# A change to a kernel

A Trainium2 kernel in raw Bass. Each change is traced through the code before it is run; then its result is given, and at the end why.

## The inputs

From the reference program:

~~~python
D_MODEL = 1024
BATCH = 1
SEQ = 256
DEPTH = 2
HEAD_DIM = 64
BLOCK_Q = 128
ROPE_THETA = 10000.0
LN_EPS = 1e-5
N_SB_HEADS = D_MODEL // (2 * HEAD_DIM)
N_DSA_HEADS = D_MODEL // (2 * HEAD_DIM)
N_IDX_HEADS = 4
IDX_DIM = 64
DSA_TOPK_MAX = 256
N_DIFF_HEADS = D_MODEL // (2 * HEAD_DIM)
DIFF_DIM = HEAD_DIM
D_FF = ((-(-8 * D_MODEL // 3)) + 255) // 256 * 256
SB_W = N_SB_HEADS * HEAD_DIM
DSA_W = N_DSA_HEADS * HEAD_DIM
EVEN_SPLITS = (SB_W, SB_W, SB_W, DSA_W, HEAD_DIM, HEAD_DIM, N_IDX_HEADS * IDX_DIM, IDX_DIM, N_IDX_HEADS)
EVEN_IN = sum(EVEN_SPLITS)
EVEN_OUT = SB_W + DSA_W
DIFF_W = N_DIFF_HEADS * 2 * DIFF_DIM
N_EVEN = (DEPTH + 1) // 2
N_ODD = DEPTH // 2
ALPHA = (2 * DEPTH) ** 0.25
BETA = (8 * DEPTH) ** -0.25
F32 = jnp.float32
DEPTH_2 = 1
N_META = 16
HGRN_HEADS = 8
HGRN_EXPAND = 128
HGRN_FDIM = HGRN_HEADS * HGRN_EXPAND
HGRN_VDIM = D_MODEL
HGRN_HEAD_V = HGRN_VDIM // HGRN_HEADS
CONV_DIM = D_MODEL
CONV_WIDTH = 3
D_FF_2 = 2816
FFN_CONV_WIDTH = 3
def setup_inputs(seed=0):
    out = dict(first_inputs(seed))
    for name, value in second_inputs(seed + 1).items():
        if name != "x":
            out[name + "_2"] = value
    return out
def setup_inputs(seed=0):
    import zlib
    import numpy as np
    out = dict(_drawn_inputs(seed))
    spreads = {}
    factors = {'lam_q1': 187.456,
     'lam_k1': 36.576,
     'lam_q2': 8.0,
     'lam_k2': 8.0,
     'subln_g': 8.0,
     'lb_param_2': 8.0,
     'attn_norm_w_2': 2.86,
     'hgrn_norm_w_2': 31.603,
     'ffn_norm_w_2': 13.736,
     'ffn_conv_b_2': 20.764,
     'final_norm_w_2': 21.499}
    for name, (base, spread) in spreads.items():
        noise = np.random.default_rng([zlib.crc32(name.encode()), seed]).standard_normal(out[name].shape)
        drawn = base * np.exp(spread * noise) if base else spread * noise
        out[name] = jnp.asarray(drawn.astype(out[name].dtype))
    for name, factor in factors.items():
        out[name] = (out[name] * factor).astype(out[name].dtype)
    return out
~~~

## The kernel

This version passes the check below. Parts that the changes do not touch are left out, as marked.

~~~python
from contextlib import ExitStack
import math
import numpy as np
import concourse.bass as bass
from concourse import mybir
ACT = mybir.ActivationFunctionType
ALU = mybir.AluOpType
AX = mybir.AxisListType
F32 = mybir.dt.float32
F32R = mybir.dt.float32r
I32 = mybir.dt.int32
U32 = mybir.dt.uint32
D = 1024
S = 256
M0 = 16
L2 = M0 + S
LC = L2 + 2
FF = 2816
KD = 8
KF = 22
ALPHA = 4.0 ** 0.25
LAMBDA_INIT = 0.8 - 0.6 * math.exp(-0.3)
EPS1 = 1e-5
EPS2 = 1e-6
NEG = -3.0e38
TOPK = 64
IDX_SCALE = 0.125
BIG = -1.0e30
MAGIC = 1.5 * 2.0 ** 23
TWO_PI = 2.0 * math.pi
# ... lines 31 to 33 left out
SET_EXP = "natural_log_exp_and_others"
SET_SILU = "silu_and_others"
SET_SIG = "sigmoid_and_others"
TOK = slice(M0, L2)
TILES = (slice(0, 128), slice(128, 384))
K_ID, K_INV, K_SGN, K_ONE, K_TRI, K_LM, K_OWN, K_MSB, K_MC, K_END = 0, 128, 129, 130, 162, 290, 370, 402, 530, 658
V_BM, V_LMG, V_LMB, V_LFG, V_LFB, V_SUB, V_HG, V_C = 0, 96, 112, 128, 144, 160, 161, 162
V_LB, V_AN, V_CW, V_FN, V_FCW, V_FCB, V_END = 170, 186, 194, 218, 226, 292, 314
FIRST_MODS = 8
BY_VECTOR = {18, 19, *range(22, 38), 46, 47}
MODS = [(0, ch, s) for s in range(4) for ch in (1, 0)] + [(0, ch, s) for ch in (2, 4, 3, 5) for s in range(4)]
MODS += [(1, ch, s) for ch in (1, 0, 2, 4, 3, 5) for s in range(4)]
def constants():
# ... lines 47 to 56 left out
    c[:, K_OWN:K_OWN + 32] = np.tile(np.eye(32), (4, 1))
# ... lines 58 to 62 left out
    def __init__(self, handle):
        self.handle, self.n, self.due = handle, 0, {0: 0.0}
def due(*marks):
    return max(counter.due[n] for counter, n in marks)
def cols(ap):
    n = 1
    for s in ap.shape[1:]:
        n *= s
    return n
def psum(ap):
    return "PSUM" in str(ap.space).upper()
def columns(*scalars):
    return sum(isinstance(s, bass.AP) for s in scalars)
class Engine:
    LAG, WAKE = 0.13, 0.0
    def __init__(self, engine, handle):
        self.e, self.done, self.clock, self.last, self.mark = engine, Counter(handle), 0.0, None, None
    def wait_ge(self, counter, n):
        if n > 0:
            self.e.wait_ge(counter.handle, n)
            if counter.due[n] + self.WAKE > self.clock:
                self.clock = counter.due[n] + self.WAKE
        return self
    def queued(self, instruction, length):
        self.last, self.mark = instruction, None
        self.clock += length
        return self
    def inc(self, counter=None):
        if self.mark is None:
            counter = counter or self.done
            counter.n += 1
            counter.due[counter.n] = self.clock + self.LAG
            self.last.then_inc(counter.handle, 1)
            self.mark = counter, counter.n
        assert counter is None or counter is self.mark[0]
        return self.mark
    def settle(self):
        return self.wait_ge(*self.inc())
class Tensor(Engine):
    LAG, WAKE = 0.17, 0.07
    def mm(self, out, lhsT, rhs, start, stop, pos=None):
        kw = {} if pos is None else {"tile_position": pos}
        length = cols(out) / 2400.0 + 0.0015 if rhs.dtype == F32R else max(cols(out), cols(lhsT)) / (1200.0 if lhsT.shape[0] == 64 else 600.0) + 0.003
        return self.queued(self.e.matmul(out, lhsT, rhs, start=start, stop=stop, skip_group_check=True, **kw), length if pos is None else max(length * cols(lhsT) / 128, 0.048))
    def tr(self, out, in_, ident):
        return self.queued(self.e.transpose(out, in_, ident), 0.115)
class Scalar(Engine):
    def act(self, out, in_, func, bias=0.0, scale=1.0, accum=None):
        kw = {} if accum is None else {"accum_out": accum}
        if func != ACT.Copy:
            kw["bias"] = bias
        length = (0.05 if psum(in_) else 0.09) + cols(in_) / 1200.0 + 0.093 * (columns(bias, scale) + (accum is not None))
        return self.queued(self.e.activation(out, in_, func, scale=scale, **kw), length)
    def table(self, name):
        self.clock += 1.28
        self.e.preload_act_table_set(name)
class Vector(Engine):
    RATE, FAST = 960.0, 1920.0
    def one(self, out, in_):
        return 0.07 + cols(out) / (self.RATE if psum(in_) else self.FAST)
    def copy(self, out, in_):
        return self.queued(self.e.tensor_copy(out, in_), self.one(out, in_))
    def memset(self, ap, value):
        return self.queued(self.e.memset(ap, value), 0.01 + cols(ap) / self.FAST)
    def tt(self, out, a, b, op):
        return self.queued(self.e.tensor_tensor(out, a, b, op), 0.07 + cols(out) / self.RATE)
    def ts(self, out, a, s1, op0, s2=None, op1=None):
        length = self.one(out, a) + 0.06 * columns(s1, s2)
        if s2 is None:
            return self.queued(self.e.tensor_scalar(out, a, s1, None, op0), length)
        return self.queued(self.e.tensor_scalar(out, a, s1, s2, op0, op1), length)
    def stt(self, out, a, s, b, op0, op1):
        return self.queued(self.e.scalar_tensor_tensor(out, a, s, b, op0, op1), 0.07 + cols(out) / self.RATE + 0.06 * columns(s))
    def red(self, out, in_, op, negate=False):
        return self.queued(self.e.tensor_reduce(out, in_, AX.X, op, negate=negate), 0.07 + cols(in_) / self.RATE)
    def recip(self, out, in_):
        return self.queued(self.e.reciprocal(out, in_), 0.07 + cols(out) / self.RATE)
    def max8(self, out, in_):
        return self.queued(self.e.max(out, in_), 0.07 + cols(in_) / self.RATE)
    def strike(self, out, best, in_, value):
        return self.queued(self.e.match_replace(out, best, in_, value), 0.07 + cols(in_) / self.RATE)
    def where(self, out, mask, data):
        return self.queued(self.e.copy_predicated(out, mask, data), 0.07 + cols(out) / self.RATE)
class Loader(Vector):
    RATE, FAST = 410.0, 1100.0
    end = 0.0
    def dma(self, out, in_, counter):
        Loader.end = max(Loader.end, self.clock + 0.9) + out.shape[0] * cols(out) * 4 / 360.0e3
        counter.n += 16
        counter.due[counter.n] = Loader.end + 0.95
        self.e.dma_start(out, in_).then_inc(counter.handle, 16)
        return counter, counter.n
    def causal(self, ap):
        return self.queued(self.e.affine_select(ap, ap, [[-1, 128]], ALU.is_ge, NEG, 0, 1), 0.3)
class Track:
    def __init__(self, bits):
        self.bits, self.at, self.over = bits, 0.0, False
    def go(self, now):
        while not self.over and self.at <= now:
            at = next(self.bits, "over")
            if at == "over":
                self.over = True
            elif at is None:
                return
            else:
                self.at = at
class Plan:
    def __init__(self):
        self.slots, self.halves = [], []
    def slot(self, w, n0, n, k0=0, k=KD):
        self.slots.append((w.rearrange("(k p) n -> p k n", p=128)[:, k0:k0 + k, n0:n0 + n], k, n))
        return len(self.slots) - 1
    def use(self, *pairs):
        self.halves += pairs
    def whole(self, *slots):
        for s in slots:
            self.use((s, 0), (s, 1))
    def together(self, *slots):
        self.use(*[(s, h) for h in (0, 1) for s in slots])
def plan_weights(D_):
    p = Plan()
    W = D_["w_in_even"][0]
# ... lines 185 to 193 left out
    def out_small(w, order):
        s = [p.slot(w, 256 * g, 256) for g in range(4)]
        a, b = order
        p.use(*[(s[g], h) for g in range(3) for h in (a, b)], (s[3], 0), (s[3], 1))
        return s
    def ffn(l):
        gate, up = [], []
        for s in range(KF // 2):
            gate.append(p.slot(D_["w_gate"][l], 256 * s, 256))
            up.append(p.slot(D_["w_up"][l], 256 * s, 256))
            p.together(gate[s], up[s])
        down = [[p.slot(D_["w_down"][l], 256 * j, 256, k0, k) for k0, k in ((0, 8), (8, 8), (16, 6))] for j in range(4)]
        for d in down:
            p.whole(*d)
        return gate, up, down
    p.even_out = out_small(D_["w_out_even"][0], (0, 1))
    p.ffn0 = ffn(0)
    W = D_["w_in_odd"][0]
# ... lines 212 to 217 left out
    W = D_["w_in_2"][0]
    chunk = lambda c: [p.slot(W, c * D + 256 * s, 256) for s in range(4)]
    p.forget, p.value, p.query = chunk(1), chunk(2), chunk(0)
    p.together(*p.forget[:2])
# ... lines 222 to 245 left out
RAW, UNITS = 3, 8
def allocate(nc, ctx):
    m = Memory()
    def sb(name, shape, dt=F32, c=ctx):
        return c.enter_context(nc.sbuf_tensor(name, shape, dt))[:]
# ... lines 251 to 257 left out
    m.idR, m.msbR, m.mcR = (sb(n, [128, 128], F32R) for n in ("idR", "msbR", "mcR"))
    m.ones = sb("ones", [128, 4, 128])
    m.V = sb("V", [128, V_END])
    m.MOD = sb("MOD", [128, 96])
# ... lines 262 to 328 left out
    m.ps = [ctx.enter_context(nc.psum_tensor(f"ps{i}", [128, 512], F32))[:] for i in range(8)]
# ... lines 330 to 334 left out
def diag(ps):
    return ps.rearrange("p (b n) -> p b n", n=256)[:, :, 0:128]
def bc(ap, n):
    return ap.unsqueeze(1).to_broadcast([ap.shape[0], n, ap.shape[1]])
def pair(ap):
    return ap.rearrange("p (b n) -> p b n", b=2)
class Kernel:
    pass
def turn(k, idle=False):
    now = k.pe.clock
    for t in list(k.tracks):
        t.go(now)
        if t.over:
            k.tracks.remove(t)
    weights_ahead(k)
    needed = k.mods_queued < k.mods_soon
    if needed and k.quiet < 3 or idle and not k.summing and (needed or k.mods_queued not in BY_VECTOR):
        k.mods.go(now)
def pace(k, when):
    for _ in range(20000):
        at = when()
        if at is not None and at <= k.pe.clock:
            return
        before = k.pe.clock
        turn(k, True)
        if k.pe.clock == before:
            k.pe.clock += 0.05
    raise RuntimeError("the queues wait for each other")
def start(k, bits, first=False):
    t = Track(bits)
    k.tracks.insert(0 if first else len(k.tracks), t)
    return t
def free(k, *banks):
    return all(k.bank[b].n == k.uses[b] for b in banks)
def read_out(k, *banks):
    return due(*((k.bank[b], k.uses[b]) for b in banks))
def emptied(k, *banks):
    while not free(k, *banks):
        yield None
    yield read_out(k, *banks)
    if not free(k, *banks):
        yield from emptied(k, *banks)
def fill(k, *banks):
    assert free(k, *banks)
    for b in banks:
        k.pe.wait_ge(k.bank[b], k.uses[b])
        k.uses[b] += 1
def fill_next(k, *banks):
    pace(k, lambda: read_out(k, *banks) if free(k, *banks) else None)
    fill(k, *banks)
def step(k, slot):
    return 4 if k.plan.slots[slot][1] > 2 else 1
def load_slot(k):
    n = k.loads
    src, rows, width = k.plan.slots[n]
    r = n % RAW
    if n >= RAW:
        k.sp.wait_ge(*k.low[k.plan.last_half[n - RAW]])
    k.sp.dma(k.m.raw[r][:, 0:rows * width].rearrange("p (k n) -> p k n", k=rows), src, k.raw_in[r])
    k.loads += 1
def half_parts(k, n):
    m = k.m
    slot, h = k.plan.halves[n]
    _, rows, width = k.plan.slots[slot]
    k0 = h * step(k, slot)
    kk = min(rows, k0 + step(k, slot)) - k0
    return m.raw[slot % RAW][:, k0 * width:(k0 + kk) * width], m.hi[n % UNITS][:, 0:kk * width], m.lo[n % UNITS][:, 0:kk * width]
def split_high(k):
    n = len(k.high)
    slot, _ = k.plan.halves[n]
    raw, hi, _ = half_parts(k, n)
    k.act.wait_ge(k.raw_in[slot % RAW], 16 * (slot // RAW + 1))
    if n >= UNITS:
        k.act.wait_ge(*k.multiplied[n - UNITS])
    k.high[n] = k.act.act(hi, raw, ACT.Copy).inc()
def split_low(k):
    n = len(k.low)
    raw, hi, lo = half_parts(k, n)
    k.low[n] = k.dve.wait_ge(*k.high[n]).tt(lo, raw, hi.bitcast(F32), ALU.subtract).inc()
def weights_ahead(k):
    now, plan = k.pe.clock, k.plan
    load_first(k)
    while not k.first_loads and k.loads < len(plan.slots) and (k.loads < RAW or plan.last_half[k.loads - RAW] in k.low):
        load_slot(k)
    while len(k.low) < len(k.high) and due(k.high[len(k.low)]) <= max(now, k.dve.clock) + 0.1:
        split_low(k)
    while len(k.high) < len(plan.halves):
        n = len(k.high)
        slot, _ = plan.halves[n]
        if slot >= k.loads or (n >= UNITS and n - UNITS not in k.multiplied):
            return
        ready = due((k.raw_in[slot % RAW], 16 * (slot // RAW + 1)), *([k.multiplied[n - UNITS]] if n >= UNITS else []))
        if ready > now + 0.3:
            return
        if n - k.begun >= 2 and k.hold or n - k.begun >= 3 and max(k.act.clock, k.dve.clock) > now + 0.2:
            return
        if k.quiet and n - k.begun >= 4 - k.quiet:
            return
        split_high(k)
def spare(k):
    while len(k.low) - k.begun < (3, 3, 2, 1)[2 if k.hold and not k.quiet else k.quiet]:
        yield None
def half_of(k, slot, h):
    n = k.plan.number[slot, h]
    pace(k, lambda: due(k.high[n], k.low[n]) if n in k.low else None)
    k.begun = max(k.begun, n + 1)
    _, rows, width = k.plan.slots[slot]
    kk = min(rows, (h + 1) * step(k, slot)) - h * step(k, slot)
    view = lambda a: a[n % UNITS][:, 0:kk * width].rearrange("p (k n) -> p k n", k=kk)
    return n, view(k.m.hi), view(k.m.lo)
def multiply(k, jobs, ks, x, x0, xs, x_low, first, last, fresh=False, spent=(0, 1), read=None):
    pe = k.pe
    for n, i in enumerate(ks):
        pace(k, lambda: due(x_low[x0 + i]) if x_low[x0 + i] else None)
        if fresh:
            pe.wait_ge(*x_low[x0 + i])
        xh, xl = x[0][:, x0 + i, xs], x[1][:, x0 + i, xs]
        seen = {}
        for out, slot, c, opens in jobs:
            st = step(k, slot)
            number, hi, lo = half_of(k, slot, i // st)
            new = slot not in seen and (n == 0 or i % st == 0)
            seen[slot] = number
            if new:
                pe.wait_ge(*k.high[number])
            pe.mm(out, hi[:, i % st, c], xh, first and opens and n == 0, False)
            pe.mm(out, hi[:, i % st, c], xl, False, False)
            if new:
                pe.wait_ge(*k.low[number])
            pe.mm(out, lo[:, i % st, c], xh, False, last and i == ks[-1])
            turn(k)
        if read is not None:
            read[i] = pe.inc()
        for slot, number in seen.items():
            st = step(k, slot)
            if i // st in spent and (i == ks[-1] or ks[n + 1] // st != i // st):
                k.multiplied[number] = pe.inc()
    return pe.inc()
def blocks(k, banks, slot, xs, fresh=False):
    m = k.m
    n = xs.stop - xs.start
    shared = len(banks) == 1
    fill_next(k, *banks)
    jobs = [(m.ps[banks[0]][:, i * n:i * n + n] if shared else m.ps[banks[i]][:, 0:n], slot, slice(i * 128, i * 128 + 128), i == 0 or not shared) for i in range(2)]
    return multiply(k, jobs, range(KD), (m.hH, m.hL), 0, xs, k.h_low, True, True, fresh)
def rows(k, b, slot):
    m, pe = k.m, k.pe
    fill_next(k, b)
    for i in range(KD):
        number, hi, lo = half_of(k, slot, i // 4)
        for r in range(2):
            xs = slice(M0 + r * 128, M0 + r * 128 + 128)
            o = m.ps[b][:, r * 256:r * 256 + 256]
            if r == 0 and i % 4 == 0:
                pe.wait_ge(*k.high[number])
            pe.mm(o, m.hH[:, i, xs], hi[:, i % 4, :], i == 0 and r == 0, False)
            pe.mm(o, m.hL[:, i, xs], hi[:, i % 4, :], False, False)
            if r == 0 and i % 4 == 0:
                pe.wait_ge(*k.low[number])
            pe.mm(o, m.hH[:, i, xs], lo[:, i % 4, :], False, i == KD - 1)
            turn(k)
        if i % 4 == 3:
            k.multiplied[number] = pe.inc()
    return pe.inc()
def begin(k):
    pe, act, dve, pool, sp, m, D_ = k.pe, k.act, k.dve, k.pool, k.sp, k.m, k.D
    RV = m.RV
    vec = lambda a: a.rearrange("l (r p) -> (l r) p", p=128)
    pos_in = pool.dma(m.PI, D_["positions"].to_broadcast([128, S]), k.into["pos"])
    k.meta_in = pool.dma(m.MTR, D_["meta_tokens_2"], k.into["meta"])
    rows_ = [(2, 16 * i, vec(D_[n])) for i, n in enumerate(("ln_mix_g", "ln_mix_b", "ln_ffn_g", "ln_ffn_b"))]
    rows_ += [(2, 64, D_["subln_g"]), (2, 65, D_["hgrn_norm_w_2"])]
    rows_ += [(3, 0, vec(D_["lb_param_2"])), (3, 16, vec(D_["attn_norm_w_2"])),
              (3, 24, D_["conv_w_2"].rearrange("o l (r p) -> (o l r) p", p=128)), (3, 48, vec(D_["ffn_norm_w_2"]))]
    rows_ += [(4, 0, D_["ffn_conv_w_2"].rearrange("o l (r p) -> (o l r) p", p=128)), (4, 66, vec(D_["ffn_conv_b_2"]))]
    rows_ += [(5, i, D_[n]) for i, n in enumerate(("lam_q1", "lam_k1", "lam_q2", "lam_k2"))]
    for g, r, src in rows_:
        k.rows_in = pool.dma(RV[r:r + src.shape[0], g, 0:src.shape[1]], src, k.into["rows"])
    c_in = sp.dma(RV[0:8, 0, :], vec(D_["c"]), k.into["c"])
    ident_in = sp.dma(m.CST[:, 0:K_TRI], D_["cst"][:, 0:K_TRI], k.into["ident"])
    bm_in = sp.dma(RV[0:96, 1, :], vec(D_["b_mod"]), k.into["bm"])
    k.first_loads = list("mmxwwmmwwmmwwmmww")
    load_first(k)
    x_in = sp.dma(m.XR, D_["x"].rearrange("b (t p) d -> p (b t) d", p=128), k.into["x"])
    k.first_loads.pop(0)
    load_first(k)
    sp.dma(m.CST[:, K_TRI:K_MSB], D_["cst"][:, K_TRI:K_MSB], k.into["cst"])
    cst_in = sp.dma(m.MSK, D_["cst"][:, K_MSB:K_END], k.into["cst"])
    ident = m.CST[:, K_ID:K_ID + 128]
    dve.memset(m.ones[:, 0, :], 1.0 / D)
    dve.memset(m.ones[:, 1, :], 1.0 / 512)
    dve.memset(m.ones[:, 2, :], 1.0 / 128)
    dve.memset(m.ones[:, 3, :], -1.0)
    dve.memset(m.eps[:, 0:1], EPS1)
    k.ones_done = dve.memset(m.eps[:, 1:2], EPS2).inc()
    act.table(SET_SILU)
    fill(k, 4, 5, 6)
    c_turned = pe.wait_ge(*c_in).wait_ge(*ident_in).tr(m.ps[4][:, 0:8], RV[0:8, 0, :], ident[0:8, 0:8]).inc()
    silu = act.wait_ge(*c_turned).act(m.ST[:, 0:8], m.ps[4][:, 0:8], ACT.Silu).inc()
    k.silu_c = dve.wait_ge(*silu).copy(m.SC32, m.ST[:, 0:8].unsqueeze(2).to_broadcast([128, KD, 32])).inc()
    bm_turned = pe.wait_ge(*bm_in).tr(m.ps[5][:, 0:96], RV[0:96, 1, :], ident[0:96, 0:96]).inc()
    bm = dve.wait_ge(*bm_turned).copy(m.V[:, 0:96], m.ps[5][:, 0:96]).inc()
    dve.settle()
    for l in range(2):
        for ch in (1, 4):
            v = m.V[:, l * 48 + ch * 8:l * 48 + ch * 8 + 16]
            dve.ts(v, v, 1.0, ALU.add)
    k.b_mod = dve.inc()
    ang, turns, r = m.ANG
    inv, sgn = m.CST[:, K_INV:K_INV + 1], m.CST[:, K_SGN:K_SGN + 1]
    dve.wait_ge(*pos_in).wait_ge(*ident_in).copy(ang, m.PI).settle().ts(ang, ang, inv, ALU.mult)
    for out, turn_ in ((m.SIN, 0.0), (m.COS, 0.25)):
        dve.settle().ts(turns, ang, 1.0 / TWO_PI, ALU.mult, turn_, ALU.add)
        dve.settle().ts(turns, turns, MAGIC, ALU.add).settle().ts(turns, turns, -MAGIC, ALU.add)
        dve.settle()
        if out is m.COS:
            dve.wait_ge(*sine)
        dve.stt(r, turns, -C1, ang, ALU.mult, ALU.add)
        dve.settle().stt(r, turns, -C2, r, ALU.mult, ALU.add).settle().stt(r, turns, -C3, r, ALU.mult, ALU.add)
        dve.settle().ts(r, r, turn_ * TWO_PI, ALU.add, 3.1415925, ALU.min)
        angle = dve.settle().ts(r, r, -3.1415925, ALU.max).inc()
        sine = act.wait_ge(*angle).act(out, r, ACT.Sin, scale=sgn if out is m.SIN else 1.0).inc()
    k.rope_tables = sine
    pace(k, lambda: due(x_in))
    pe.wait_ge(*x_in)
    k.x_cols = [None] * KD
    def transpose(j2, b):
        for i in range(2):
            for t in range(2):
                at = i * S + t * 128
                pe.tr(m.ps[b][:, at:at + 128], m.XR[:, t, (2 * j2 + i) * 128:(2 * j2 + i + 1) * 128], ident)
        return pe.inc()
    for j2 in range(4):
# ... lines 568 to 572 left out
        turned = transpose(j2, b)
        k.x_cols[2 * j2] = k.x_cols[2 * j2 + 1] = act.wait_ge(*turned).act(m.LT[:, 512 * j2:512 * j2 + 512], m.ps[b], ACT.Copy).inc(k.bank[b])
    turn(k)
    def centred():
        yield k.pe.clock + 40.0
        mean = m.ST[:, 56:58]
        dve.wait_ge(*x_in).red(mean, m.XR, ALU.add).settle().ts(mean, mean, 1.0 / D, ALU.mult).settle()
        dve.wait_ge(*turned)
        for t in range(2):
            less = dve.ts(m.XR[:, t, :], m.XR[:, t, :], mean[:, t:t + 1], ALU.subtract).inc()
        while not k.q:
            yield None
        for j2 in range(4):
# ... lines 586 to 591 left out
            X = m.XA[:, 2 * j2:2 * j2 + 2, M0:]
            k.x[2 * j2] = k.x[2 * j2 + 1] = act.wait_ge(*columns_).act(X, pair(m.ps[b]), ACT.Copy, scale=ALPHA).inc(k.bank[b])
    k.q = {}
    start(k, centred())
    def masks():
        yield due(cst_in)
        dve.wait_ge(*cst_in).copy(m.idR, ident).copy(m.msbR, m.MSK[:, 0:128])
        k.masks = dve.copy(m.mcR, m.MSK[:, 128:256]).inc()
    start(k, masks())
def vectors(k, lane):
# ... lines 602 to 623 left out
    yield due(products)
    dots = pe.wait_ge(*products).mm(p1[:, 0:2], m.ones[0:64, 3, :], lam[0:64, 4:6], True, True).inc()
    yield due(dots)
    exps = act.wait_ge(*dots).act(lam[:, 6:8], p1[:, 0:2], ACT.Exp, scale=-1.0).inc(k.bank[b1])
    yield due(exps)
    nlam = k.nlam = m.DER[:, 79:80]
    dve.wait_ge(*exps).tt(nlam, lam[:, 7:8], lam[:, 6:7], ALU.subtract)
    dve.settle().ts(nlam, nlam, -LAMBDA_INIT, ALU.add)
    v = m.V[:, V_SUB:V_SUB + 1]
    k.vectors = dve.wait_ge(*copied).ts(v, v, 1.0 - LAMBDA_INIT, ALU.mult).inc()
    lb, om, mx, e1 = (m.DER[:, 32 + 8 * i:40 + 8 * i] for i in range(4))
    k.bounds = lb, om
# ... lines 636 to 642 left out
    dve.wait_ge(*exps).tt(e1, lb, e1, ALU.add).settle().recip(e1, e1).settle().tt(lb, lb, e1, ALU.mult)
    k.bounded = dve.settle().ts(om, lb, -1.0, ALU.mult, 1.0, ALU.add).inc()
def load_mod(k):
    n = k.mod_loads
# ... lines 647 to 658 left out
def modulation(k):
    def bank_of(n):
        while MODS[n] not in k.mod:
            yield None
        yield due(k.mod[MODS[n]])
    for n, (l, ch, s) in enumerate(MODS):
        b = n if n < len(k.m.MW) else n % 2
# ... lines 666 to 677 left out
            tensor_mod(k, n, b)
            if s % 2:
                yield from half_chunk(k, n)
        k.mods_queued += 1
def load_first(k):
    while k.first_loads:
        n = k.mod_loads if k.first_loads[0] == "m" else k.loads
        if k.first_loads[0] == "m" and (n < len(k.m.MW) or n % 2 in k.mod_sums):
            load_mod(k)
        elif k.first_loads[0] == "w" and (n < RAW or k.plan.last_half[n - RAW] in k.low):
            load_slot(k)
        else:
            return
        k.first_loads.pop(0)
def more_mods(k):
    if k.mod_loads < len(MODS):
        load_mod(k)
def first_mod(k, n, b):
    pe, m = k.pe, k.m
    ps = m.ps[(3, 7)[n % 2]]
    pe.wait_ge(*k.mod_loaded[n])
    if n == 0:
        pe.wait_ge(*k.silu_c)
    elif n > 1:
        pe.wait_ge(*k.mod[MODS[n - 2]])
    for i in range(2):
        for g in range(4):
            c = 2 * g + i
            pe.mm(ps[32 * g:32 * g + 32, 0:256], m.SC32[:, c, :], m.MW[b][:, 256 * c:256 * c + 256], i == 0, i == 1, pos=(0, 32 * g))
    k.mod_sums[n] = pe.inc()
    if k.first_loads:
        load_first(k)
    elif n >= FIRST_MODS - 2:
        more_mods(k)
    k.mods_queued += 1
def quarter_chunk(k, n):
    pe, dve, m = k.pe, k.dve, k.m
    l, ch, s = MODS[n]
    ps, at = m.ps[(3, 7)[n % 2]], 256 * (n % 2)
    yield due(k.mod_sums[n])
    row = dve.wait_ge(*k.mod_sums[n]).copy(m.MR[:, at:at + 256], ps[:, 0:256]).inc()
    yield due(row)
    pe.wait_ge(*row)
    for i in range(2):
        pe.tr(ps[:, 256 + 128 * i:384 + 128 * i], m.MR[:, at + 128 * i:at + 128 * i + 128], m.CST[:, K_ID:K_ID + 128])
    k.turned = pe.inc()
    yield due(k.turned)
    c0 = l * 48 + ch * 8 + 2 * s
    dve.wait_ge(*k.turned)
    if n == 0:
        dve.wait_ge(*k.b_mod)
    k.mod[l, ch, s] = summed(k, ps[:, 256:512], c0)
def summed(k, ps, c0):
    dve, m = k.dve, k.m
    n = cols(ps) // 128
    mod = m.MOD[:, c0:c0 + n]
    dve.red(mod, ps.rearrange("p (j g n) -> p j g n", g=4, n=32)[:, :, :, 0], ALU.add)
    return dve.settle().tt(mod, mod, m.V[:, V_BM + c0:V_BM + c0 + n], ALU.add).inc()
def tensor_mod(k, n, b):
    pe, m = k.pe, k.m
    s = MODS[n][2]
    pe.wait_ge(*k.mod_loaded[n])
    if s % 2 == 0:
        pe.wait_ge(*k.mod[MODS[n - 1]])
    for g in range(4):
        pe.mm(m.ps[3][32 * g:32 * g + 32, :], m.SC32[:, s % 2 * 4 + g, :], m.MW[b][:, 512 * g:512 * g + 512], s % 2 == 0, s % 2 == 1, pos=(0, 32 * g))
    k.mod_sums[n] = pe.inc()
    more_mods(k)
def vector_mod(k, n, b):
# ... lines 747 to 749 left out
    for i in range(4):
        c = s % 2 * 4 + i
        w, by = m.MW[b][:, 512 * i:512 * i + 512], m.SC32[:, c, 0:1]
        if c == 0:
            dve.wait_ge(*k.turned).ts(m.MR, w, by, ALU.mult)
        else:
            dve.settle().stt(m.MR, w, by, m.MR, ALU.mult, ALU.add)
# ... lines 757 to 761 left out
    if s % 2:
        yield due(k.mod_sums[n])
        pe.wait_ge(*k.mod_sums[n])
        for g in range(4):
            sums = pe.mm(m.ps[3][32 * g:32 * g + 32, 0:128], m.CST[:, K_ONE:K_ONE + 32], m.MR[:, 128 * g:128 * g + 128], True, True, pos=(0, 32 * g)).inc()
        yield due(sums)
        row = dve.wait_ge(*sums).copy(m.MR[:, 0:128], m.ps[3][:, 0:128]).inc()
        yield due(row)
        k.turned = pe.wait_ge(*row).tr(m.ps[3][:, 128:256], m.MR[:, 0:128], m.CST[:, K_ID:K_ID + 128]).inc()
        yield due(k.turned)
        c0 = l * 48 + ch * 8 + s // 2 * 4
        k.mod[l, ch, s] = dve.wait_ge(*k.turned).tt(m.MOD[:, c0:c0 + 4], m.ps[3][:, 128:256:32], m.V[:, V_BM + c0:V_BM + c0 + 4], ALU.add).inc()
def half_chunk(k, n):
    pe, dve, m = k.pe, k.dve, k.m
    l, ch, s = MODS[n]
    ps = m.ps[3]
    yield due(k.mod_sums[n])
    row = dve.wait_ge(*k.mod_sums[n]).copy(m.MR, ps).inc()
    yield due(row)
    pe.wait_ge(*row)
    for i in range(4):
        pe.tr(ps[:, 128 * i:128 * i + 128], m.MR[:, 128 * i:128 * i + 128], m.CST[:, K_ID:K_ID + 128])
    k.turned = pe.inc()
    yield due(k.turned)
    dve.wait_ge(*k.turned)
    k.mod[l, ch, s] = summed(k, ps, l * 48 + ch * 8 + s // 2 * 4)
def mod_columns(k, l, ch, j=0, n=8):
    c0 = l * 48 + ch * 8 + j
    return k.m.MOD[:, c0:c0 + n]
def modulated(k, j):
    act, dve, m = k.act, k.dve, k.m
    t = m.LT[:, 256 * j:256 * j + 256]
    shift = (0, 0, j // 2)
    pace(k, lambda: due(k.mod[shift]) if shift in k.mod else None)
    x = dve.wait_ge(*k.x_cols[j]).wait_ge(*k.mod[shift]).ts(t, t, mod_columns(k, 0, 1, j, 1), ALU.mult, mod_columns(k, 0, 0, j, 1), ALU.add).inc()
    hi = act.wait_ge(*x).act(m.hH[:, j, TOK], t, ACT.Copy).inc()
    k.h_low[j] = dve.wait_ge(*hi).tt(m.hL[:, j, TOK], t, m.hH[:, j, TOK].bitcast(F32), ALU.subtract).inc()
def even(k):
    m, P = k.m, k.plan
    h = (m.hH, m.hL)
    k.rope_jobs, k.roped = [], {}
    banks = (0, 1, 2, 4, 5, 6)
    widths = (128, 128, 128, 68) + (128,) * 8
    fill_next(k, *banks)
    y = [None] * 6
    for s in range(4):
        modulated(k, 2 * s)
        modulated(k, 2 * s + 1)
        jobs = []
        for i, w in enumerate(widths):
            bank, n, wide = banks[i // 2], i % 2, i >= 4
            at = 128 * (i - 4 * wide)
            jobs.append((m.ps[bank][0:w, n * S:n * S + S], P.even_first[s][wide], slice(at, at + w), n == 0))
        if s < 3:
            multiply(k, jobs, (0, 1), h, 2 * s, TOK, k.h_low, s == 0, False, True)
        else:
            y[0] = y[1] = multiply(k, jobs[:4], (0, 1), h, 2 * s, TOK, k.h_low, False, True, True)
            start(k, keys(k, y[:2]))
            y[2:] = [multiply(k, jobs[4:], (0, 1), h, 2 * s, TOK, k.h_low, False, True)] * 4
    k.act.table(SET_EXP)
    k.k_, k.v, k.scored, k.chosen = {}, {}, None, None
    start(k, ropes(k, 4))
    start(k, index(k))
    start(k, by_act(k, y[3], 4, m.QS[:, 2:4, :], 0.125, k.q, 1))
    start(k, by_dve(k, y[5], 6, m.KS[:, 2:4, :], k.k_, 1))
    start(k, by_act(k, y[2], 2, m.QS[:, 0:2, :], 0.125, k.q, 0))
    start(k, by_dve(k, y[4], 5, m.KS[:, 0:2, :], k.k_, 0))
    start(k, vectors(k, 1))
    jobs = [lambda k, lane, c=c: stick(k, lane, c) for c in range(4)] + [lambda k, lane, c=c: dsa(k, lane, c) for c in range(4)]
    for i in range(2):
        start(k, lane_of(k, i, jobs))
    rest = P.even_rest
    start(k, by_dve(k, rows(k, 2, rest[0]), 2, m.VS[:, :, 0:256], k.v, 0))
    start(k, by_act(k, rows(k, 1, rest[1]), 1, m.VS[:, :, 256:512], 1.0, k.v, 1))
    for i, b in enumerate((0, 2)):
        k.rope_jobs.append((blocks(k, (b,), rest[2 + i], TOK), b, m.RD[:, 4 + 2 * i:6 + 2 * i, :], 0.125, 2 + i))
def by_act(k, y, b, out, scale, result, key):
    yield due(y)
    result[key] = k.act.wait_ge(*y).act(out, pair(k.m.ps[b]), ACT.Copy, scale=scale).inc(k.bank[b])
def by_dve(k, y, b, out, result, key):
    yield due(y)
    result[key] = k.dve.wait_ge(*y).copy(out, pair(k.m.ps[b])).inc(k.bank[b])
def lane_of(k, i, jobs):
    while jobs:
        yield from jobs.pop(0)(k, i)
def keys(k, y):
# ... lines 848 to 853 left out
        ps = m.ps[i]
# ... lines 855 to 862 left out
    ps = m.ps[0]
# ... lines 864 to 869 left out
    dve.wait_ge(*turned).copy(m.VD, ps[:, 0:128].rearrange("p (r n) -> p r n", r=2))
    k.v_dsa = dve.ts(m.WIX, ps[:, 128:136].rearrange("p (r n) -> p r n", r=2), 0.5, ALU.mult).inc(k.bank[0])
def ropes(k, n):
    act, dve, m = k.act, k.dve, k.m
    tmp = m.RT
    done = None
    for i in range(n):
        while len(k.rope_jobs) <= i:
            yield None
        y, b, out, scale, key = k.rope_jobs[i]
        yield due(y)
        if b is not None:
            y = act.wait_ge(*y).act(out, pair(m.ps[b]), ACT.Copy, scale=scale).inc(k.bank[b])
            yield due(y)
        act.wait_ge(*y)
# ... lines 885 to 897 left out
def index(k):
# ... lines 899 to 906 left out
        pb, ps = hd % 2 * 64, m.ps[4 + hd]
# ... lines 908 to 911 left out
    for hd in range(4):
        yield due(logits[hd])
        relu[hd] = act.wait_ge(*logits[hd]).act(m.t4[hd][:, 0:384], m.ps[4 + hd][:, 0:384], ACT.Relu, scale=IDX_SCALE).inc(k.bank[4 + hd])
    dve.wait_ge(*k.v_dsa)
    for hd in range(4):
# ... lines 917 to 920 left out
        for n, sl in enumerate(TILES):
            r, w = m.t4[hd][:, sl], m.WIX[:, n, hd:hd + 1]
            if hd == 0:
                dve.ts(m.SCO[:, sl], r, w, ALU.mult)
            else:
                dve.stt(m.SCO[:, sl], r, w, m.SCO[:, sl], ALU.mult, ALU.add)
# ... lines 927 to 943 left out
    dve.tt(m.CUR[0], cur, m.SCO, ALU.is_equal)
    k.chosen = dve.settle().ts(m.MADD, m.CUR[0], BIG, ALU.mult).inc()
def stick(k, lane, c):
    pe, act, dve, m = k.pe, k.act, k.dve, k.m
    tri, none = m.CST[:, K_TRI:K_TRI + 128], m.ones[:, 3, :]
    b0, b1 = banks = (4 + 2 * lane, 5 + 2 * lane)
    while c // 2 not in k.q or c // 2 not in k.k_ or k.scored is None:
# ... lines 951 to 954 left out
    ps = [m.ps[b] for b in banks]
# ... lines 956 to 965 left out
    for i in range(2):
        yield due(scores[i])
        act.wait_ge(*scores[i]).act(a[i], ps[i][:, 0:384], ACT.Abs).settle().act(a[i], a[i], ACT.Exp, scale=-1.0)
        soft[i] = act.settle().act(a[i], a[i], ACT.Ln, bias=1.0).inc()
    for i in range(2):
# ... lines 971 to 988 left out
def heads_out(k, b, c, out):
    act, dve, m = k.act, k.dve, k.m
    while k.vectors is None or k.x[KD - 1] is None:
        yield None
    yield due(out)
    hi = act.wait_ge(*out).wait_ge(*k.vectors).wait_ge(*k.x[KD - 1]).act(m.oH[:, c, :], m.ps[b][:, 0:S], ACT.Copy).inc()
    yield due(hi)
    k.o_low[c] = dve.wait_ge(*hi).tt(m.oL[:, c, :], m.ps[b][:, 0:S], m.oH[:, c, :].bitcast(F32), ALU.subtract).inc(k.bank[b])
def dsa(k, lane, c):
# ... lines 998 to 1004 left out
    ps = [m.ps[b] for b in banks]
# ... lines 1006 to 1026 left out
    for i in range(2):
# ... lines 1028 to 1030 left out
        for n, sl in enumerate(TILES):
            scaled[i] = dve.ts(s[i][:, sl], s[i][:, sl], over[:, n:n + 1], ALU.mult).inc()
    for i in range(2):
        yield due(scaled[i])
# ... lines 1035 to 1081 left out
def odd(k):
# ... lines 1083 to 1085 left out
    start(k, ropes(k, 8))
    jobs = [lambda k, lane, h=h: diff(k, lane, h) for h in range(8)]
    for i in range(3):
        start(k, lane_of(k, i, jobs))
# ... lines 1090 to 1102 left out
def diff(k, lane, h):
# ... lines 1104 to 1111 left out
    ps = m.ps[b], m.ps[7]
# ... lines 1113 to 1166 left out
    act.settle().act(ss, ss, ACT.Ln, scale=1.0 / 128, bias=m.eps[:, 0:1])
# ... lines 1168 to 1177 left out
    yield due(turned)
    hi = act.wait_ge(*turned).act(m.oH[:, h, :], ps[0][:, 256:512], ACT.Copy, scale=sub).inc()
    yield due(hi)
    k.o_low[h] = dve.wait_ge(*hi).stt(m.oL[:, h, :], ps[0][:, 256:512], sub, m.oH[:, h, :].bitcast(F32), ALU.mult, ALU.subtract).inc(k.bank[b])
def layer_norm(k, where, l, chunk, g, b, to=None, x=None, freed=None, early=True):
    pe, act, dve, pool, m = k.pe, k.act, k.dve, k.pool, k.m
    LT = [m.LT[:, 256 * i:256 * i + 256] for i in range(9)]
# ... lines 1185 to 1191 left out
    ones, d = m.ones, m.DER
    gate = mod_columns(k, l, chunk)
    T = lambda i: m.T[:, i, TOK]
    X = lambda i: m.XA[:, i, TOK]
# ... lines 1196 to 1200 left out
    def maps():
# ... lines 1202 to 1207 left out
        else:
# ... lines 1209 to 1211 left out
            yield due(k.mod[l2, ch, 3], k.vectors)
            dve.wait_ge(*k.mod[l2, ch, 3]).wait_ge(*k.vectors)
            dve.tt(hs, g, mod_columns(k, l2, ch + 1), ALU.mult)
            dve.tt(hb, b, mod_columns(k, l2, ch + 1), ALU.mult)
# ... lines 1216 to 1218 left out
    def split():
# ... lines 1220 to 1243 left out
        for j in range(KD):
            while td[j] is None:
                yield None
            yield due(td[j])
            high = act.wait_ge(*td[j]).act(x[0][:, j, TOK], T(j), ACT.Copy, scale=hs[:, j:j + 1]).inc()
            yield due(high)
            k.x_low[j] = dve.wait_ge(*high).stt(x[1][:, j, TOK], T(j), hs[:, j:j + 1], x[0][:, j, TOK].bitcast(F32), ALU.mult, ALU.subtract).inc()
# ... lines 1251 to 1255 left out
    while (l, chunk, 3) not in k.mod:
        yield None
    dve.wait_ge(*k.mod[l, chunk, 3])
    if to is None:
        dve.memset(k.mean_row[:, 0:M0], 0.0)
        dve.memset(k.rstd_row[:, 0:M0], 1.0)
    def residual(j):
        bank, c0 = where[j]
        last = where[j + 1:j + 2] != [(bank, S)]
        td[j] = dve.wait_ge(*k.y[j]).wait_ge(*k.x[j]).stt(T(j), m.ps[bank][:, c0:c0 + S], gate[:, j:j + 1], X(j), ALU.mult, ALU.add).inc(k.bank[bank] if last else None)
    def arrived(j):
        while j not in k.y:
            yield None
        yield due(k.y[j])
    def square(j):
        squared[j] = act.wait_ge(*td[j]).act(sq[j], T(j), ACT.Square).inc()
# ... lines 1272 to 1294 left out
    if where[6][0] == where[7][0]:
        pe.wait_ge(*td[6]).mm(mean, ones[:, 0, :], T(6), True, False)
        yield due(squared[6])
        pe.wait_ge(*squared[6]).mm(var, ones[:, 0, :], sq[6], True, False)
    else:
        part = dve.settle().tt(acc, acc, T(6), ALU.add).inc()
        total = pool.wait_ge(*squared[6]).settle().tt(sqa, sqa, sq[6], ALU.add).inc()
        yield due(part)
    alone = where[6][0] != where[7][0]
    pe.wait_ge(*part).mm(mean, ones[:, 0, :], acc, alone, False)
    yield due(total)
    pe.wait_ge(*total).mm(var, ones[:, 0, :], sqa, alone, False)
    yield from arrived(7)
    residual(7)
    square(7)
    k.quiet = 0
    yield due(td[7])
    mean_done = pe.wait_ge(*td[7]).mm(mean, ones[:, 0, :], T(7), False, True).inc()
    yield due(squared[7])
    var_done = pe.wait_ge(*squared[7]).mm(var, ones[:, 0, :], sq[7], False, True).inc()
    k.summing = False
    e = [None] * KD
    def less_mean(*blocks_):
        for i in blocks_:
            e[i] = dve.tt(T(i), T(i), ms, ALU.subtract).inc()
# ... lines 1320 to 1364 left out
    for i in range(0, KD, 2):
        if to is not None:
            for j in (i, i + 1):
                t = pool.tt(T(j), T(j), rstd, ALU.mult).inc()
                yield due(t)
                new[j] = act.wait_ge(*t).act(X(j), T(j), ACT.Identity, scale=ag[:, j:j + 1], bias=ab[:, j:j + 1]).inc()
        else:
            t = pool.tt(T(i), T(i), rstd, ALU.mult).inc()
# ... lines 1373 to 1378 left out
FRESH = (2, 4, 5, 0)
def fresh(k, slots):
    m = k.m
    fill_next(k, *FRESH)
    jobs = [(m.ps[FRESH[2 * i + n]][:, 0:S + 2], slot, slice(n * 128, n * 128 + 128), True) for i, slot in enumerate(slots) for n in range(2)]
    return multiply(k, jobs, range(KD), (m.hH, m.hL), 0, slice(M0 - 2, L2), k.x_low, True, True, True, (0, 1), k.x_read)
# ... lines 1385 to 1406 left out
    before = k.mods_soon
# ... lines 1408 to 1454 left out
def rms_norm(k, n0, w, b, r, u, x=None):
    pe, act, dve, pool, m = k.pe, k.act, k.dve, k.pool, k.m
    n = L2 - n0
    ps = m.ps[b][:, 0:n]
    k.r = None
    for j in range(KD):
# ... lines 1461 to 1480 left out
        if j == 1:
            yield from emptied(k, b)
            fill(k, b)
        mean = pe.wait_ge(*square).mm(ps, m.ones[:, 0, :], sq, j == 1, j == KD - 1).inc()
    yield due(mean)
    act.wait_ge(*mean).act(r, ps, ACT.Ln, bias=m.eps[:, 1:2]).inc(k.bank[b])
# ... lines 1487 to 1501 left out
def hybrid(k):
# ... lines 1503 to 1511 left out
    def forget(j, b, y):
        while k.mean is None:
            yield None
        yield due(y, k.mean)
        f, c = parts(j)
        dve.wait_ge(*y).wait_ge(*k.mean).copy(c, m.ps[b][:, L2:LC]).settle()
        products[j] = dve.stt(f, k.mean_row, c[:, 0:1], m.ps[b][:, 0:L2], ALU.mult, ALU.add).inc(k.bank[b])
# ... lines 1519 to 1537 left out
    VC = m.LT[0:M0, 704:1728]
# ... lines 1539 to 1555 left out
    def query(j, b, y):
        while None in k.f:
            yield None
        yield due(y)
        if j == 0:
            act.table(SET_SILU)
        k.q[j] = act.wait_ge(*y).act(m.Q[:, j, 14:], m.ps[b][:, 0:L2 - 14], ACT.Silu).inc(k.bank[b])
        if j == KD - 1:
            act.table(SET_EXP)
    order = iter([(0, 2), (1, 4)] * 2 + [(0, 3), (1, 2)] * 14)
    def project(slot, n0, evacuate, s, fresh=False):
        banks = next(order)
        y = blocks(k, banks, slot, slice(n0, L2), fresh)
        for i in range(2):
            start(k, evacuate(2 * s + i, banks[i], y))
# ... lines 1571 to 1589 left out
    def cgate(j, b, y):
        yield due(y)
        while j >= 4 and conv[j - 4] is None:
            yield None
        act.wait_ge(*y)
        if j >= 4:
            act.wait_ge(*conv[j - 4])
        gated_[j] = act.act(m.S2[j % 4][:, 0:260], m.ps[b][:, 0:260], ACT.Copy).inc(k.bank[b])
    def xconv(j, b, y):
        while gated_[j] is None:
            yield None
        yield due(y, gated_[j])
        c, Y = m.S2[j % 4][:, 0:260], m.YB[:, j, :]
        cx = dve.wait_ge(*gated_[j]).wait_ge(*y).tt(c, c, m.ps[b][:, 0:260], ALU.mult).inc(k.bank[b])
        yield due(cx)
        tap = act.wait_ge(*cx).act(Y, c[:, 0:258], ACT.Copy, scale=col(V_CW, j)).inc()
        yield due(tap)
        dve.wait_ge(*tap).stt(Y, c[:, 1:259], col(V_CW + 8, j), Y, ALU.mult, ALU.add)
        conv[j] = dve.settle().stt(Y, c[:, 2:260], col(V_CW + 16, j), Y, ALU.mult, ALU.add).inc()
    def bgate(j, b, y):
        while conv[j] is None:
            yield None
        yield due(y, conv[j])
        Y = m.YB[:, j, :]
        yb[j] = dve.wait_ge(*y).wait_ge(*conv[j]).tt(Y, Y, m.ps[b][:, 0:258], ALU.mult).inc(k.bank[b])
# ... lines 1615 to 1617 left out
    OT = m.T[:, :, 14:]
# ... lines 1619 to 1671 left out
def recur(k, lane, VC):
# ... lines 1673 to 1675 left out
    Q, K, F, W = m.Q[:, hs, :], m.K[:, hs, :], m.F[:, hs, :], m.W[lane]
    X = (m.LT[:, 1856:2400], m.LB[:, 0:544])[lane].rearrange("p (h n) -> p h n", h=4)
    CC = m.LT[0:M0, 1728 + 64 * lane:1792 + 64 * lane].rearrange("p (h n) -> p h n", h=4)
    SQ = [m.LB[:, at:at + 258] for at in (544 + 516 * lane, 802 + 516 * lane)]
    A = m.T[:, 4 * lane, 0:256].rearrange("p (g n) -> p g n", g=8)
# ... lines 1681 to 1687 left out
    ps = m.ps[b]
# ... lines 1689 to 1708 left out
        mm = 1 << lv
        wide = L2 if lv < 4 else 256
        b = banks[1 - lv % 2]
        ps = m.ps[b]
# ... lines 1713 to 1796 left out
    for h in range(4):
        j = 4 * lane + h
        V = m.VAB[:, :, j * 128:j * 128 + 128]
# ... lines 1800 to 1816 left out
        fill(k, b1)
        mean = pe.wait_ge(*square).mm(p1[:, 0:258], m.ones[:, 2, :], sq, True, True).inc()
        yield due(mean)
        act.wait_ge(*mean).act(sq, p1[:, 0:258], ACT.Ln, bias=m.eps[:, 1:2]).inc(k.bank[b1])
# ... lines 1821 to 1823 left out
def hybrid_out(k):
# ... lines 1825 to 1831 left out
    def residual(j, b, y):
        yield due(y)
        X = m.XA[:, j, 14:]
        k.x_new[j] = dve.wait_ge(*y).wait_ge(*k.x[j]).tt(X, X, m.ps[b][:, xs], ALU.add).inc(k.bank[b])
# ... lines 1836 to 1852 left out
def ffn2(k):
    pe, act, dve, sp, m, D_, P = k.pe, k.act, k.dve, k.sp, k.m, k.D, k.plan
    fnw_in = sp.wait_ge(*k.out2).dma(m.FNW, D_["final_norm_w_2"].rearrange("(o n) -> o n", o=1).to_broadcast([128, D]), k.into["fnw"])
    HR = m.T.rearrange("p j n -> p (j n)")[:, 0:2 * D].rearrange("p (r n) -> p r n", r=2)
# ... lines 1857 to 1960 left out
    for r in range(2):
# ... lines 1962 to 1974 left out
        added = dve.wait_ge(*squares).red(ss, sums, ALU.add).inc()
        act.wait_ge(*added).act(ss, ss, ACT.Ln, scale=1.0 / D, bias=m.eps[:, 1:2])
        scale = act.settle().act(rstd, ss, ACT.Exp, scale=-0.5).inc()
        by_act = act.settle().act(rows_[:, 768:], rows_[:, 768:], ACT.Copy, scale=rstd).inc()
        by_dve = dve.wait_ge(*scale).ts(rows_[:, 0:768], rows_[:, 0:768], rstd, ALU.mult).inc()
        stored = sp.wait_ge(*by_dve).wait_ge(*by_act).dma(k.out[0, r * 128:r * 128 + 128, :], rows_, k.stored)
    sp.wait_ge(*stored)
def program(nc, args, out):
    with ExitStack() as ctx:
# ... lines 1984 to 1986 left out
        sem = lambda name: ctx.enter_context(nc.semaphore(name))
# ... lines 1988 to 1997 left out
        k.mod_loaded, k.mod_sums, k.mod, k.vectors, k.normed = {}, {}, {}, None, []
        k.x, k.h_low, k.o_low = ([None] * KD for _ in range(3))
        Loader.end = 0.0
        P = k.plan
# ... lines 2002 to 2005 left out
        def norm(where, l, chunk, at_g, at_b, *rest, **more):
            k.y = {}
            return layer_norm(k, where, l, chunk, g(at_g, l), g(at_b, l), *rest, **more)
# ... lines 2009 to 2028 left out
_INS = ['x', 'c', 'positions', 'w_mod', 'b_mod', 'w_in_even', 'w_out_even', 'w_in_odd', 'lam_q1', 'lam_k1', 'lam_q2', 'lam_k2',
# ... lines 2030 to 2032 left out
_OUTS = [((1, 256, 1024), 'float32')]
def kernel(**inputs):
# ... lines 2035 to 2043 left out
    for name in _INS + ["cst"]:
        a = arrays[f"in_{name}_dram"]
        args[name] = nc.dram_tensor(f"in_{name}_dram", a.shape, _mybir.dt.from_np(a.dtype), kind="ExternalInput").ap()
    shape, dtype = _OUTS[0]
    out = nc.dram_tensor("out_0_dram", shape, _mybir.dt.from_np(_np.dtype(dtype)), kind="ExternalOutput").ap()
# ... lines 2049 to 2052 left out
~~~

## The check

Each version is built for the chip and then run in the instruction-level simulator with its race detector on. The run must end, and the outputs must be finite and agree with the reference within bounds. A version can fail by a data race, a semaphore race, a deadlock, NaN or inf, wrong values, a read of memory that it has not written, or a refusal by the build. The simulator fills memory that was never written with NaN and refuses most reads of bytes that still belong to an earlier tile. The race detector takes semaphore waits and drains, with what follows from them, as order. Queue order serves between TensorE's matmuls and transposes, except in the row-tile case below; on another engine it does not order a compute instruction's write after an earlier compute instruction's read, whatever the distance. It also counts as data races, when nothing orders them, two engines on one PSUM bank and 32-partition quadrant, reads included; two matmuls from different row tiles of one tiling mode into one bank and quadrant; and two Pool instructions in which different Q7 cores both read or both write the same 16 partitions, the cores being counted from each operand's start partition. A wait on an engine's compute instruction covers its earlier compute instructions. Most reads of SBUF or PSUM bytes last written under another tensor's name are refused, padding included.

## Change 1, to the kernel above

~~~diff
--- before.py
+++ after.py
@@ -496,6 +496,10 @@
         if i % 4 == 3:
             k.multiplied[number] = pe.inc()
     return pe.inc()
+def keep_clock(k, n):
+    ones = k.m.ones.rearrange("p a n -> p (a n)")
+    for _ in range(n):
+        k.pe.mm(k.m.ps[0][:, 0:256], ones[:, 0:128], ones[:, 0:256], True, True)
 def begin(k):
     pe, act, dve, pool, sp, m, D_ = k.pe, k.act, k.dve, k.pool, k.sp, k.m, k.D
     RV = m.RV
@@ -529,11 +533,15 @@
     k.ones_done = dve.memset(m.eps[:, 1:2], EPS2).inc()
     act.table(SET_SILU)
     fill(k, 4, 5, 6)
+    pe.wait_ge(*k.ones_done)
+    keep_clock(k, 1)
     c_turned = pe.wait_ge(*c_in).wait_ge(*ident_in).tr(m.ps[4][:, 0:8], RV[0:8, 0, :], ident[0:8, 0:8]).inc()
     silu = act.wait_ge(*c_turned).act(m.ST[:, 0:8], m.ps[4][:, 0:8], ACT.Silu).inc()
     k.silu_c = dve.wait_ge(*silu).copy(m.SC32, m.ST[:, 0:8].unsqueeze(2).to_broadcast([128, KD, 32])).inc()
+    keep_clock(k, 3)
     bm_turned = pe.wait_ge(*bm_in).tr(m.ps[5][:, 0:96], RV[0:96, 1, :], ident[0:96, 0:96]).inc()
     bm = dve.wait_ge(*bm_turned).copy(m.V[:, 0:96], m.ps[5][:, 0:96]).inc()
+    keep_clock(k, 5)
     dve.settle()
     for l in range(2):
         for ch in (1, 4):
@@ -705,6 +713,8 @@
             c = 2 * g + i
             pe.mm(ps[32 * g:32 * g + 32, 0:256], m.SC32[:, c, :], m.MW[b][:, 256 * c:256 * c + 256], i == 0, i == 1, pos=(0, 32 * g))
     k.mod_sums[n] = pe.inc()
+    if n < 2:
+        keep_clock(k, 2 - n)
     if k.first_loads:
         load_first(k)
     elif n >= FIRST_MODS - 2:
@@ -791,9 +801,9 @@
 def modulated(k, j):
     act, dve, m = k.act, k.dve, k.m
     t = m.LT[:, 256 * j:256 * j + 256]
-    shift = (0, 0, j // 2)
-    pace(k, lambda: due(k.mod[shift]) if shift in k.mod else None)
-    x = dve.wait_ge(*k.x_cols[j]).wait_ge(*k.mod[shift]).ts(t, t, mod_columns(k, 0, 1, j, 1), ALU.mult, mod_columns(k, 0, 0, j, 1), ALU.add).inc()
+    scale, shift = (0, 1, j // 2), (0, 0, j // 2)
+    pace(k, lambda: due(k.mod[scale], k.mod[shift]) if scale in k.mod and shift in k.mod else None)
+    x = dve.wait_ge(*k.x_cols[j]).wait_ge(*k.mod[scale]).wait_ge(*k.mod[shift]).ts(t, t, mod_columns(k, 0, 1, j, 1), ALU.mult, mod_columns(k, 0, 0, j, 1), ALU.add).inc()
     hi = act.wait_ge(*x).act(m.hH[:, j, TOK], t, ACT.Copy).inc()
     k.h_low[j] = dve.wait_ge(*hi).tt(m.hL[:, j, TOK], t, m.hH[:, j, TOK].bitcast(F32), ALU.subtract).inc()
 def even(k):
@@ -807,6 +817,8 @@
     for s in range(4):
         modulated(k, 2 * s)
         modulated(k, 2 * s + 1)
+        if s == 0:
+            keep_clock(k, 4)
         jobs = []
         for i, w in enumerate(widths):
             bank, n, wide = banks[i // 2], i % 2, i >= 4
~~~

### Trace

1. Hunks in order.
- H1: new `keep_clock(k, n)`: n fp32 matmuls, `start=True, stop=True`, out `ps[0][:, 0:256]`, lhsT `ones[:, 0:128]`, rhs `ones[:, 0:256]` of the flattened `m.ones`. No waits, no increments.
- H2: in `begin`, `pe.wait_ge(*k.ones_done)`, then `keep_clock` with 1, 3 and 5 around the two transposes into `ps[4]` and `ps[5]`.
- H3: in `first_mod`, `keep_clock(k, 2 - n)` for n = 0, 1, after `k.mod_sums[n] = pe.inc()`.
- H4: `modulated` adds a wait on `k.mod[0, 1, j // 2]`.
- H5: in `even`, `keep_clock(k, 4)` at s = 0, after `fill_next(k, *banks)` (banks 0, 1, 2, 4, 5, 6) and before the first `multiply`.

2. H1, legality. `m.ones = sb("ones", [128, 4, 128])` is F32; flattened it is [128, 512]. K = 128, M = 128, N = 256 fp32 = 1 KiB, inside one 2 KiB bank. The output is PSUM, the inputs SBUF, and the view merges only free dims. The build has nothing here to refuse.

3. H2, reads of `ones`. The matmul reads columns 0:256, planes 0 and 1, written by `dve.memset(m.ones[:, 0, :], 1.0 / D)` and `dve.memset(m.ones[:, 1, :], 1.0 / 512)`. `k.ones_done` is the increment on the sixth memset, a later VectorE instruction, and a wait on an engine's compute instruction covers its earlier compute instructions. `pe.wait_ge(*k.ones_done)` precedes every `keep_clock`, so the bytes are written, under that name, before the first read. That memset waits on nothing from TensorE, so no cycle forms.

4. H2, marks. Does a dummy matmul steal an increment? `queued` resets `self.mark`, and `inc` attaches to `self.last`. `c_turned` and `bm_turned` take `.inc()` directly on their transposes. In H3 `pe.inc()` comes before the dummies, and `k.mod_sums[n]` keeps its tuple. After H5 the next printed `pe.inc()` in `multiply` follows real matmuls. A bare `pe.inc()` landing on a dummy would only signal later. Counter values are generated by `counter.n += 1` and stay consistent.

5. H2, bank 0 in `begin`. `fill(k, 4, 5, 6)` claims other banks. The first nine dummies write bank 0 before `transpose(j2, b)` in TensorE's queue; the Trainium skill ("PSUM — Partial Sum Buffer") states that matmuls start and complete in program order. ScalarE reads `m.ps[b]` only after `wait_ge(*turned)`, which covers those earlier dummies. The concurrent readers, `silu` on `ps[4]` and `bm` on `ps[5]`, are on other banks. Ordered, whatever b is.

6. H3, when does `first_mod` run? Through `k.mods.go(now)` in `turn`, presumably; the call site in `modulation` is left out. `turn` is reached in `pace(k, lambda: due(x_in))` with `idle=True`, before the x transposes, at `turn(k)` after them, and in `fill_next` and `modulated` in `even`. `first_loads = "mmxww..."` loads mods 0 and 1 before x, so on the modelled clock they are due before `x_in`. The pace loop runs until the PE clock reaches `due(x_in)`, calling `k.mods.go` each trip provided `needed or k.mods_queued not in BY_VECTOR`; 0 and 1 are not in `BY_VECTOR`. So n = 0 (two dummies) and likely n = 1 (one dummy) are queued before the transposes, and step 5 covers them.

7. Could a late H3 dummy hit bank 0 while ScalarE copies x out of it? That needs b = 0 in the `for j2 in range(4)` loop and n = 1 queued after that transpose, with no wait on `k.bank[0]`. The choice of b (lines 568 to 572) is left out. Four trips run against three banks filled in advance (4, 5, 6), so one trip refills or takes another bank. If it were bank 0, the dummy would both race with `act(m.LT[...], m.ps[b], ACT.Copy)` and overwrite data. The extra dummies advance the PE clock (about 0.43 each, nine of them about 3.9), which makes mods 0 and 1 more probably due inside the pace loop. The printed lines do not show b = 0; the fault is possible but not established.

8. H3, tiling. The tiled matmuls use `pos=(0, 32 * g)`: one row tile, four column tiles, into banks 3 and 7. The dummy is untiled and writes bank 0, so it is neither the same bank nor the same tiling mode. Its `start=True` clears written-bits only in bank 0; the group in `ps[3]` or `ps[7]` has closed with `i == 1` anyway.

9. H5, order. `fill_next` calls `k.pe.wait_ge(k.bank[b], k.uses[b])` for bank 0, which emits a wait only if `k.uses[b]` is above 0, so any counted earlier reader of bank 0 is done before the four dummies. The next readers of `ps[0]` are in `keys(k, y[:2])`, started after the s = 3 multiply and gated on y. H3 dummies queued inside `modulated`'s pace come after the same call.

10. H5, accumulation. Jobs into bank 0: i = 0 gives `ps[0][0:128, 0:256]`, opens; i = 1 gives `ps[0][0:128, 256:512]`, does not open. At s = 0, n = 0 job 0's first matmul has `first and opens and n == 0` true. The same skill page says that flag clears the bits of the whole bank on the written quadrants and overwrites. All four quadrants are written, so the dummy values in 0:256 are replaced, and job 1 finds clear bits in 256:512 and overwrites as before. The results are unchanged.

11. Can a dummy land inside that open group? `turn(k)` inside `multiply` can queue mods. A dummy there would clear bank 0's bits and corrupt the sum. But `modulated(k, 0)` paces until `(0, 1, 0)` and `(0, 0, 0)`, that is `MODS[0]` and `MODS[1]`, are in `k.mod`; `quarter_chunk` sets these only after `k.mod_sums[n]`, and the dummies are issued in the same call of `first_mod` with no yield. Both batches precede the first `multiply`; n ≥ 2 issues none, and s = 1, 2, 3 skip H5.

12. H4. For j = 0, 1 the keys are `MODS[0]`, `MODS[1]`; j = 4, 5 give `MODS[4]`, `MODS[5]`; j = 6, 7 give `MODS[6]`, `MODS[7]`. All eight are below `FIRST_MODS` and produced by `quarter_chunk`. Each mark is a VectorE increment already queued when the pace ends, so the self-wait is met. The operands of `ts` are unchanged; this only adds order.

13. Schedule shift. The modelled clock moves, so tracks interleave differently. The printed handoffs (`split_high`, `split_low`, `load_slot`, `first_mod`) carry explicit waits on marks rather than on timing. Left-out code cannot be checked for this.

14. Weighing. No fault is certain. The possible ones are a bank-0 conflict of an H3 dummy with the x copies (step 7), depending on unseen lines, and an order lost by the shifted schedule. The riskiest shown access is H5's write into the claimed bank 0, closed by the opening `start` of job 0 and, if bank 0 has a counted earlier reader, by the wait in `fill`. The forecast is a pass.

Verdict before the run: it passes the check (chance of passing: 80 in 100).

### Result

The version passed the check. It also gave the right result on a Trainium2 chip.

## Why change 1 passed

A near version failed with a data race:

~~~text
RaceCondition: Single-core race (core 0)
READ(MOD) without proper synchronization with prior op WRITE(MOD) which is DVE instruction #36, but this READ is only synchronized with DVE instructions through #35.
Prior Instruction I-225 : DVE TensorTensor wait:S[dve_done]>=27 out=[dt.float32@MOD_set+8:[[96, 128], [1, 2]]] in=[dt.float32@MOD_set+8:[[96, 128], [1, 2]], dt.float32@V_set+8:[[314, 128], [1, 2]]] op=AluOpType.add  update:S[dve_done]++1
[cut]
~~~

From that version to this one:

~~~diff
--- before.py
+++ after.py
@@ -802,7 +802,7 @@
     act, dve, m = k.act, k.dve, k.m
     t = m.LT[:, 256 * j:256 * j + 256]
-    shift = (0, 0, j // 2)
-    pace(k, lambda: due(k.mod[shift]) if shift in k.mod else None)
-    x = dve.wait_ge(*k.x_cols[j]).wait_ge(*k.mod[shift]).ts(t, t, mod_columns(k, 0, 1, j, 1), ALU.mult, mod_columns(k, 0, 0, j, 1), ALU.add).inc()
+    scale, shift = (0, 1, j // 2), (0, 0, j // 2)
+    pace(k, lambda: due(k.mod[scale], k.mod[shift]) if scale in k.mod and shift in k.mod else None)
+    x = dve.wait_ge(*k.x_cols[j]).wait_ge(*k.mod[scale]).wait_ge(*k.mod[shift]).ts(t, t, mod_columns(k, 0, 1, j, 1), ALU.mult, mod_columns(k, 0, 0, j, 1), ALU.add).inc()
     hi = act.wait_ge(*x).act(m.hH[:, j, TOK], t, ACT.Copy).inc()
     k.h_low[j] = dve.wait_ge(*hi).tt(m.hL[:, j, TOK], t, m.hH[:, j, TOK].bitcast(F32), ALU.subtract).inc()
~~~

The weak place is the read of `MOD` in `modulated`. Its `ts` takes `mod_columns(k, 0, 1, j, 1)` as scale; for j = 0 that is column 0·48 + 1·8 + 0 = 8. `summed` writes it for `MODS[0] = (0, 1, 0)` with `c0` = 8 and two columns: the message's prior write, the add to `MOD_set+8` from `V_set+8`. The reader is cut from the message; it is likely this `ts`.

The rule: a VectorE read of VectorE's earlier write needs a wait or an explicit drain, as the race detector enforces. The Trainium skill ("VectorE: DVE Perf Modes") agrees that a fresh per-partition scalar can be read stale, but says one intervening VectorE op also removes that; the detector counts only waits and drains.

The original kernel waited only on `shift`. That sufficed because `MODS[0]`'s add was likely queued before `MODS[1]`'s, and a wait covers earlier instructions of that engine. In the near version the read was ordered only through #35 and the scale write was #36, likely because the `keep_clock` matmuls moved the modelled clock and the shift's add was queued first. The added `wait_ge(*k.mod[scale])`, with the pace on both keys, orders the read whichever add comes first.

Bank 0 has no earlier reader for the wait in `fill` to cover, and job 0's opening `start` overwrites the dummy values.

The trace in hindsight. One clause is wrong: step 7 says that the extra dummies make mods 0 and 1 more probably due inside the pace loop, but `pace` returns once the PE clock reaches `due(x_in)`, so a clock moved on can only shorten that loop. Step 12 held the deciding line but passed it as "this only adds order"; the near version shows that wait is needed once the schedule shifts. Step 13 named the shift without tying it to `MOD`, and step 14 ranked the bank-0 write in `even` as riskiest instead. Steps 6 and 7 rested on left-out lines of `modulation` and `begin`; step 11's "no yield" is about `first_mod`, which is printed whole and holds none. The pass settles step 7's doubt: no bank-0 conflict with the x copies arose. It settles step 13's doubt for this schedule only.

To carry over. When a change moves the build-time schedule of a kernel whose queue order follows a modelled clock, check that each instruction waits on the producer of every operand it reads, same-engine scalar operands included. A single wait that covered two producers through their queue order stops covering them if that order flips.
